# A change to a kernel

A Trainium2 kernel in raw Bass. Each change is traced through the code before it is run; then its result is given, and at the end why.

## The inputs

From the reference program:

~~~python
D_MODEL = 1024
BATCH = 1
SEQ = 512
DEPTH = 2
DEC_BATCH = 8
DEC_SEQ = 1
PAST_LEN = 1024
PAGE_SIZE = 128
SB_HEADS = 8
SB_HEAD_DIM = 64
D_SB = SB_HEADS * SB_HEAD_DIM
Q_BLOCK = 128
SB_BIAS_INIT = -7.0
POOL_WINDOWS = (2, 4, 8, 16)
N_POOL_GROUPS = len(POOL_WINDOWS)
D_POOL = D_MODEL // 2
POOL_GD = D_POOL // N_POOL_GROUPS
POOL_HIST = max(POOL_WINDOWS) - 1
D_CONV = D_MODEL
CONV_WIDTH = 31
CONV_HIST = CONV_WIDTH - 1
N_EXPERT_GROUPS = 4
EXPERTS_PER_GROUP = 4
N_EXPERTS = N_EXPERT_GROUPS * EXPERTS_PER_GROUP
TOP_K_IN_GROUP = 2
D_EXPERT = D_MODEL // 2
D_PLE = 256
N_AB_LAYERS = (DEPTH + 1) // 2
N_C_LAYERS = DEPTH // 2
EPS = 1e-6
kernel_name = 'stickbreak_pool_conformer_hmoe_decoder_step'
~~~

The reference program's inputs, by name, type and shape:

~~~text
x_prompt: float32 [1, 512, 1024]
x_sample: float32 [8, 1, 1024]
p_prompt: float32 [2, 1, 512, 256]
p_sample: float32 [2, 8, 1, 256]
cache_k: float32 [1, 80, 128, 8, 64]
cache_v: float32 [1, 80, 128, 8, 64]
state_pool: float32 [1, 8, 15, 512]
state_conv: float32 [1, 8, 30, 1024]
page_table: int32 [8, 8]
norm_mix: float32 [2, 1024]
norm_ffn: float32 [2, 1024]
norm_final: float32 [1024]
w_in_ab: float32 [1, 1024, 2048]
sb_bias: float32 [1, 8]
w_pool: float32 [1, 4, 128, 128]
pool_scale: float32 [1, 512]
w_out_ab: float32 [1, 1024, 1024]
w_in_c: float32 [1, 1024, 2048]
w_dw: float32 [1, 31, 1024]
b_dw: float32 [1, 1024]
ln_g_c: float32 [1, 1024]
ln_b_c: float32 [1, 1024]
w_out_c: float32 [1, 1024, 1024]
w_rg: float32 [2, 1024, 4]
b_rg: float32 [2, 4]
w_re: float32 [2, 1024, 16]
b_re: float32 [2, 16]
w_gate_e: float32 [2, 16, 1024, 512]
w_up_e: float32 [2, 16, 1024, 512]
w_down_e: float32 [2, 16, 512, 1024]
w_ple: float32 [2, 256, 1024]
w_ple_gate: float32 [2, 1024, 1024]
b_ple_gate: float32 [2, 1024]
g_ple_gate: float32 [2, 1024]
~~~

## The kernel

This version passes the check below. Parts that the changes do not touch are left out, as marked.

~~~python
from contextlib import ExitStack
import concourse.bass as bass
from concourse import mybir
ALU = mybir.AluOpType
ACT = mybir.ActivationFunctionType
F32 = mybir.dt.float32
R32 = mybir.dt.float32r
I32 = mybir.dt.int32
AX = mybir.AxisListType.X
P = 128
D = 1024
KT = D // P
TP, TS = 512, 8
T = TP + TS
HALF = T // 2
RT, NRT = 104, 5
SBH, DH = 8, 64
# ... lines 18 to 24 left out
CW, CHIST = 31, 30
NG, NPG = 4, 4
NE = NG * NPG
# ... lines 28 to 45 left out
G_MIX, G_FFN, G_FIN, B_DW, LN_G, LN_B, B_PG, G_PG, P_SC = 0, 16, 32, 40, 48, 56, 64, 80, 96
N_PRM = 100
# ... lines 48 to 52 left out
    for layer in range(2):
# ... lines 54 to 74 left out
def unit_before(n):
    return max((m for m in range(n) if SLOT[m] == SLOT[n]), default=None)
def dense_plan():
    order = [("x", i, "dve") for i in range(5)] + [("params", 0, "dve")]
# ... lines 79 to 85 stand in the diff
        order.extend(("pT", (layer, i), "act") for i in range(2))
        for m in range(KT):
            order.append(("pvalue", (layer, m), "dve"))
            if m >= 4:
                order.append(("combine", (layer, m - 4), "dve"))
        order.append(("combine", (layer, 4), "dve"))
    def ple(layer):
        order.append(("pgate", (layer, 0), "dve"))
        norm(2 if layer == 0 else 5)
        order.extend(("pgate", (layer, m), "dve") for m in range(1, KT))
    norm(0)
    order += [("q", m, "act") for m in range(4)] + [("qrow", 0, "act")]
    order += [("k", m, "act") for m in range(4)] + [("krow", i, "act") for i in range(3)]
# ... lines 99 to 105 stand in the diff
    order += [("chist", i, "dve") for i in range(2)]
    for m in range(KT):
        order += [("cg", m, "act"), ("ca", m, "dve")]
    order += [("crow", 0, "act"), ("csrow", 0, "act")]
    order += [("convp", CONV_DVE, "act")]
    for m in range(CONV_DVE, KT):
        order += [("convp", m + 1, "act")] if m + 1 < KT else []
# ... lines 113 to 119 stand in the diff
    order += [("y", i, "act") for i in range(5)]
    jobs, drains = {}, {"act": 0, "dve": 0}
    for n, (name, i, engine) in enumerate(order):
        drains[engine] += 1
        jobs[(name, i)] = (n, engine, drains[engine])
    return jobs
JOBS = dense_plan()
BY_NUMBER = sorted(JOBS.values())
def decoder_step(nc, a, out):
    with ExitStack() as ctx:
        def sb(name, shape, dt=F32):
            return ctx.enter_context(nc.sbuf_tensor(name, shape, dt))
        def sb_parts(name, shape):
            with nc.sbuf_tensor(name, shape, F32) as whole:
                pass
            parts = sb(name + "_parts", shape, R32)
            return whole, parts
        def sem(name):
            return ctx.enter_context(nc.semaphore(name))
# ... lines 139 to 142 left out
        ps = ctx.enter_context(nc.psum_tensor("ps", [P, 8, 512], F32))
        ps_flat = ps[:].rearrange("p a b -> p (a b)")
        def slot(n):
            return ps[:, 2 * (n % 4):2 * (n % 4) + 2, :]
        hT = sb("hT", [P, KT, T])
        xnT, xnT_r = sb_parts("xnT", [P, KT, T])
        slots = [sb_parts(f"ring{i}", [P, 4096]) for i in range(RING)]
        sq = sb("sq", [P, 2, 528])
        rms = sb("rms", [P, T])
        rstd = sb("rstd", [P, T])
        ident = sb("ident", [P, P])
        tri = sb("tri", [P, P])
        before = sb("before", [P, P])
        ones = sb("ones", [P, P])
        prm = sb("prm", [P, N_PRM])
        wdw = sb("wdw", [P, KT, CW])
        wpool = sb("wpool", [P, 4, P])
        eps = sb("eps", [P, 1])
        one = sb("one", [P, 1])
        sbb = sb("sbb", [P, SBH])
        cfix = sb("cfix", [P, 4, 16])
        tab_i = sb("tab_i", [P, 2, NE * BLK], I32)
        idx = sb("idx", [P, 2, 1], I32)
        flag = sb("flag", [1, 1], I32)
        extra = sb("extra", [1, 2, EXTRA], I32)
        wts = sb("wts", [RT, 2, NRT])
        w128 = sb("w128", [P, 2, 4])
        w8 = sb("w8", [TS, 2])
        page_of = sb("page_of", [P, TS], I32)
# ... lines 172 to 178 stand in the diff
                v = v.rearrange("p (a b) -> p a b", a=shape[0])
            if len(shape) == 3:
                v = v.rearrange("p (a b c) -> p a b c", a=shape[0], b=shape[1])
            return v
        class Arena:
            def __init__(self, at=0):
                self.at = at
            def __call__(self, *shape, rows=P):
# ... lines 187 to 191 left out
                v, self.parts = (shaped(t[0:rows, self.at - size:self.at], shape) for t in (arena, arena_r))
                return v
        ar = Arena()
# ... lines 195 to 198 left out
        ar = Arena()
        qT = ar(4, T)
        kT = ar(4, T)
        v_tok = ar(NRT, 512)
# ... lines 203 to 206 left out
        zs3 = [zs[:, 0, :], zs[:, 1, :], xnT[:, 4:KT, :].rearrange("p k t -> p (k t)")[:, 0:1280]]
        ar = Arena(spans)
        k_tok = ar(NRT, 512)
# ... lines 210 to 212 left out
        hist = ar(4, TS, HIST + 1)
        qbc = ar(2, 512)
        zz = ar(TS, KEYS, SBH)
        zl = ar(TS, KEYS, SBH)
# ... lines 217 to 223 stand in the diff
        xg = ar(GATHERS, D)
        xgT = ar(KT, CAP)
        xgT_r = ar.parts
        sil = ar(F)
# ... lines 228 to 230 left out
        yo = ar(2, D)
# ... lines 232 to 236 left out
        wr = ar(KT, 20)
        br = ar(20, rows=RT)
        lg = ar(NRT, 20, rows=RT)
        rs = ar(40, NRT * 4, rows=RT)
        m1 = ar(NRT, NG, NPG, rows=RT)
        m2 = ar(NRT, NG, NPG, rows=RT)
        mt = ar(NRT, NG, NPG, rows=RT)
        cnt = ar(NRT, NE, rows=RT)
        iot = ar(CAP, rows=RT)
        io16 = ar(NE, rows=RT)
        prio = ar(NPG, rows=RT)
        vals = ar(2, NRT, rows=RT)
# ... lines 249 to 253 left out
        high = [xnT_r[:].rearrange("p k t -> p (k t)")[:, q * HU:(q + 1) * HU] for q in range(2)]
        high += [arena_r[:, q * HU:(q + 1) * HU] for q in range(2)]
        ar = Arena(routing)
        p_tok = ar(4, DPLE)
# ... lines 258 to 263 stand in the diff
        y8 = shaped(arena[0:TS, ar.at:ar.at + 2 * D], (2, D))
        part = ar(512)
        rgate = ar(T)
        ar = Arena(4 * HU + 96)
        ar(KT, TP)
        gx_hi = ar.parts
        ar = Arena()
# ... lines 271 to 273 left out
        own_rows = ar(2, D)
        ch_rows = shaped(arena[0:120, ar.at:ar.at + 2 * D], (2, D))
# ... lines 276 to 283 left out
        ar = Arena()
# ... lines 285 to 293 left out
        s_drained = {"act": sem("s_drained_act"), "dve": sem("s_drained_dve")}
# ... lines 295 to 309 left out
        s_cs, s_turned, s_own = sem("s_cs"), sem("s_turned"), sem("s_own")
        s_zf, s_zs, s_ab, s_ln = sem("s_zf"), sem("s_zs"), sem("s_ab"), sem("s_ln")
        s_sp, s_spm, s_cf, s_dd = sem("s_sp"), sem("s_spm"), sem("s_cf"), sem("s_dd")
        s_we, s_wm, s_pv, s_ot = sem("s_we"), sem("s_wm"), sem("s_pv"), sem("s_ot")
        s_zv, s_za, s_zw, s_vo = sem("s_zv"), sem("s_za"), sem("s_zw"), sem("s_vo")
        s_part, s_rows = sem("s_part"), sem("s_rows")
# ... lines 316 to 321 stand in the diff
        s_xg = [sem(f"s_xg{i}") for i in range(GATHERS)]
        s_xtf, s_xt = sem("s_xtf"), sem("s_xt")
        s_sil, s_hid, s_htf, s_ht, s_y = sem("s_sil"), sem("s_hid"), sem("s_htf"), sem("s_ht"), sem("s_y")
# ... lines 325 to 327 left out
        s_yg = [sem(f"s_yg{i}") for i in range(NRT)]
# ... lines 329 to 343 left out
        s_acc, s_xc, s_lnx, s_silu = sem("s_acc"), sem("s_xc"), sem("s_lnx"), sem("s_silu")
# ... lines 345 to 350 left out
        def fill_wait(pe, name, i):
            n = JOBS[(name, i)][0]
            if n >= 4:
                _, engine, count = BY_NUMBER[n - 4]
                pe.wait_ge(s_drained[engine], count)
            return slot(n)
        def drain_wait(eng, name, i):
            n = JOBS[(name, i)][0]
            eng.wait_ge(s_filled, n + 1)
            return slot(n)
# ... lines 361 to 370 left out
        def h_wait(eng, upd, k):
            if upd == "x":
                eng.wait_ge(s_drained["dve"], JOBS[("x", 4)][2])
            elif upd[:3] == "ple":
                eng.wait_ge(s_h, 8 * int(upd[3]) + k + 1)
            else:
                job = ("combine", (int(upd[3]), 4)) if upd[:3] == "moe" else (upd, k)
                eng.wait_ge(s_drained["dve"], JOBS[job][2])
# ... lines 379 to 422 left out
        def _(sp):
# ... lines 424 to 432 left out
            sp.dma_start(x_tok[:, :, 0:D // 2], x_src[:, :, 0:D // 2]).then_inc(s_in, 16)
            sp.dma_start(x_tok[:, :, D // 2:D], x_src[:, :, D // 2:D]).then_inc(s_rest, 16)
# ... lines 435 to 454 left out
            for layer in range(2):
# ... lines 456 to 490 left out
                with sp.If(more > 0):
                    with sp.Fori(0, EXTRA) as n:
                        column = sp.value_load(extra[0:1, 0, bass.ds(n, 1)], min_val=0, max_val=NE * BLK - 1)
                        with sp.If(column > 0):
# ... lines 495 to 499 left out
                            sp.sem_inc(ov[layer]["spdone"], 1)
# ... lines 501 to 512 left out
        def _(pool):
# ... lines 514 to 521 left out
            def link(ins):
                steps[0] += 1
                ins.then_inc(s_pool, 1)
                pool.wait_ge(s_pool, steps[0])
            pool.iota(part_of[:], [[0, 1]], base=0, channel_multiplier=1).then_inc(s_part, 1)
            link(pool.memset(ones[:], 1.0))
            link(pool.memset(ident[:], 0.0))
            link(pool.affine_select(out=ident[:], in_=ident[:], compare_op=ALU.not_equal, fill=1.0, base=0,
                                    pattern=[[-1, P]], channel_multiplier=1))
            link(pool.affine_select(out=tri[:], in_=ones[:], compare_op=ALU.is_ge, fill=0.0, base=0,
                                    pattern=[[-1, P]], channel_multiplier=1))
            link(pool.affine_select(out=before[:], in_=ones[:], compare_op=ALU.is_gt, fill=0.0, base=0,
                                    pattern=[[1, P]], channel_multiplier=-1))
            link(pool.affine_select(out=after[:], in_=ones[:], compare_op=ALU.is_gt, fill=0.0, base=0,
                                    pattern=[[-1, P]], channel_multiplier=1))
# ... lines 537 to 543 stand in the diff
                           allow_small_or_imprecise_dtypes=True))
            pool.memset(idx[:], 0).then_inc(s_const, 1)
            cache = {kind: a[f"cache_{kind}"][0].rearrange("n (s f) h d -> (n s) (f h d)", f=KEYS) for kind in "kv"}
            def load_cache(kind, b):
# ... lines 548 to 590 left out
            for h in range(SBH):
# ... lines 592 to 597 left out
                if h == 3 or h == 4:
                    load_cache("v", 3 + h)
            mask_weights(SBH - 1)
            pool.wait_ge(s_out, 16 * n_out[0])
# ... lines 602 to 608 stand in the diff
                pool.dma_start(br[:, NG:20], a["b_re"][layer].partition_broadcast(RT)).then_inc(s_rin, 16)
                kw = dict(channel_multiplier=0, allow_small_or_imprecise_dtypes=True)
                link(pool.iota(iot, [[1, CAP]], base=0, **kw))
                link(pool.iota(io16, [[1, NE]], base=0, **kw))
                link(pool.iota(prio, [[-1, NPG]], base=NPG, **kw))
                link(pool.iota(vals, [[T, 2], [RT, NRT]], base=1, channel_multiplier=1,
# ... lines 615 to 620 stand in the diff
                                            bass.IndirectOffsetOnAxis(ap=tab_i[:, 0, e * BLK:e * BLK + 1], axis=0),
                                            bounds_check=last_token, oob_is_err=False).then_inc(s_xg[e % GATHERS], 16)
                def scatter(e):
                    pool.indirect_dma_start(y_rows[layer],
# ... lines 625 to 630 left out
                pool.wait_ge(s_rc, layer + 1)
# ... lines 632 to 676 left out
                pool.sem_inc(s_scattered, 1)
                if layer == 0:
# ... lines 679 to 682 left out
                    h_wait(pool, "ple0", KT - 1)
# ... lines 684 to 697 left out
        def _(act):
            steps = [0]
            def link(ins):
                steps[0] += 1
                ins.then_inc(s_act, 1)
                act.wait_ge(s_act, steps[0])
# ... lines 704 to 711 left out
            def copy_out(name, i, dst, src_of):
                s = drain_wait(act, name, i)
                nc.scalar.activation(dst, src_of(s), ACT.Copy).then_inc(s_drained["act"], 1)
            def halves(s):
                return s[:, :, 0:HALF]
            def square(q, k, src):
                if k >= 2:
                    act.wait_ge(s_sqadd, 8 * q + k - 1)
                nc.scalar.activation(sq[:, k % 2, 0:T], src[:, k, :], ACT.Square).then_inc(s_sq, 1)
            def norm(i, upd, squared=0):
                for k in range(squared, KT):
                    h_wait(act, upd, k)
                    square(i + (i > 3), k, hT)
                s = drain_wait(act, "norm", i)
                nc.scalar.activation(rms[:].rearrange("p (a b) -> p a b", a=2), halves(s), ACT.Sqrt,
                                     bias=eps[:], scale=MULT).then_inc(s_drained["act"], 1)
            act.wait_ge(s_const, 1)
            norm(0, "x")
            two = lambda t: t.rearrange("p (a b) -> p a b", a=2)
# ... lines 731 to 752 left out
            for h in range(SBH):
# ... lines 754 to 757 left out
                nc.scalar.activation(zb, z, ACT.Identity, bias=sbb[:, h:h + 1], scale=DH ** -0.5).then_inc(s_zs, 1)
                act.wait_ge(s_ab, h + 1)
                link(nc.scalar.activation(eb, eb, ACT.Exp))
                nc.scalar.activation(eb, eb, ACT.Ln, bias=one[:], scale=1.0).then_inc(s_ln, 1)
                if h:
                    weights(h - 1)
                if h == 0:
                    act.wait_ge(s_za, 1)
                    link(nc.scalar.activation(flat(zl), flat(zl), ACT.Exp))
                    nc.scalar.activation(flat(zl), flat(zl), ACT.Ln, bias=one[:], scale=1.0).then_inc(s_zw, 1)
                if h == 1:
                    act.wait_ge(s_za, 2)
# ... lines 770 to 779 stand in the diff
                    seen = (3 if par == 0 else 2) * layer + i // 2
# ... lines 781 to 787 stand in the diff
                    act.wait_ge(s_ri, 2 * layer + n + 1)
                    v = rs[:, 0, :] if n == 0 else rs[:, 1, 0:NRT]
                    nc.scalar.activation(v, v, ACT.Exp).then_inc(s_ro, 1)
                u0 = FIRST_EXPERT[layer]
                def high_part(hu0, j, free=True):
# ... lines 793 to 798 left out
                    nc.scalar.activation(high[hu0 % 4], unit(n)[:, at:at + HU], ACT.Copy).then_inc(s_hi, 1)
                def turn_tokens(e, base=NE * layer):
                    act.wait_ge(s_xtf, base + e + 1)
                    nc.scalar.activation(xgT_r, ps[:, 6:8, :].rearrange("p a (k c) -> p (a k) c", c=CAP),
                                         ACT.Copy).then_inc(s_xt, 1)
# ... lines 804 to 809 left out
                def expert_step(e0, j, last=False, base=NE * layer):
# ... lines 811 to 827 left out
                    nc.scalar.activation(hidT_r, ps[:, 4, :].rearrange("p (k c) -> p k c", c=CAP),
                                         ACT.Copy).then_inc(s_ht, 1)
                act.wait_ge(s_filled, JOBS[("rows", (layer, NRT - 1))][0] + 1)
# ... lines 831 to 849 left out
                with act.If(more > 0):
                    with act.Fori(0, EXTRA) as n:
                        column = act.value_load(extra[0:1, 0, bass.ds(n, 1)], min_val=0, max_val=NE * BLK - 1)
                        with act.If(column > 0):
                            act.wait_ge(o["xtf"], n + 1)
                            nc.scalar.activation(xgT, ps[:, 6:8, :].rearrange("p a (k c) -> p (a k) c", c=CAP),
                                                 ACT.Copy).then_inc(o["xt"], 1)
# ... lines 857 to 859 left out
                            nc.scalar.activation(hidT, ps[:, 4, :].rearrange("p (k c) -> p k c", c=CAP),
                                                 ACT.Copy).then_inc(o["ht"], 1)
                s = drain_wait(act, "pT", (layer, 0))
                nc.scalar.activation(pT[:, :, 0:TP], s, ACT.Copy).then_inc(s_drained["act"], 1)
                s = drain_wait(act, "pT", (layer, 1))
                nc.scalar.activation(pT[:, :, TP:T], s[:, 0, 0:16].rearrange("p (k c) -> p k c", k=2),
                                     ACT.Copy).then_inc(s_drained["act"], 1)
                def gate_high(q):
# ... lines 868 to 873 left out
                    nc.scalar.activation(hi, w, ACT.Copy).then_inc(s_whi, 1)
# ... lines 875 to 877 left out
                for i in range(4):
                    act.wait_ge(s_yg[i], 32 * (layer + 1))
                    nc.scalar.activation(y0[:, i * D:(i + 1) * D], y0[:, i * D:(i + 1) * D], ACT.Copy,
                                         scale=w128[:, 0, i:i + 1]).then_inc(s_ya, 1)
                act.wait_ge(s_yg[4], 16 * (layer + 1))
                nc.scalar.activation(y8[:, 0, :], y8[:, 0, :], ACT.Copy, scale=w8[:, 0:1]).then_inc(s_ya, 1)
                for k in range(KT):
                    h_wait(act, f"moe{layer}", k)
                    nc.scalar.activation(gx_hi[:, k, :], hT[:, k, 0:TP], ACT.Copy,
                                         scale=prm[:, G_PG + 8 * layer + k:G_PG + 8 * layer + k + 1]).then_inc(s_xhi, 1)
# ... lines 888 to 894 left out
                nc.scalar.activation(part, s[:, 1, :], ACT.Copy).then_inc(s_gpart, 1)
                norm(2 if layer == 0 else 5, f"moe{layer}", squared=KT)
                for m in range(KT):
                    if m == 4:
                        act.wait_ge(s_gpf, 2 * layer + 2)
                        s = slot(JOBS[("pgate", (layer, 4))][0])
                        nc.scalar.activation(part, s[:, 1, :], ACT.Copy).then_inc(s_gpart, 1)
# ... lines 902 to 907 left out
                    if m >= 2:
                        h_wait(act, f"ple{layer}", m - 2)
# ... lines 910 to 913 left out
                for m in range(KT):
                    s = drain_wait(act, "cg", m)
                    if m >= 2:
                        act.wait_ge(s_cu, m - 1)
                    nc.scalar.activation(two(csig[:, m % 2, :]), halves(s), ACT.Sigmoid).then_inc(s_drained["act"], 1)
# ... lines 919 to 921 left out
                def pair_weights(m):
                    k = m - CONV_DVE
                    for r in range(PAIRS):
# ... lines 925 to 927 left out
                        if r < PAIRS - 1:
                            nc.scalar.activation(diag[:, r, 64:P], fold64, ACT.Copy,
                                                 scale=wdw[:, m, 2 * r + 1:2 * r + 2]).then_inc(s_diag, 1)
                        else:
                            nc.scalar.activation(diag[:, r, 64:P], fold64, ACT.Copy, scale=0.0)
                            nc.scalar.activation(dlast[:, k, :], ident[:], ACT.Copy,
                                                 scale=wdw[:, m, CW - 1:CW]).then_inc(s_diag, 1)
                def pair_sums(m):
                    copy_out("convp", m, pairs[m % 2], lambda s: s)
                def folded(m):
                    s = drain_wait(act, "conv", m)
                    nc.scalar.activation(acc[:, m, 0:TP], s[:, 0, :], ACT.Identity,
                                         bias=prm[:, B_DW + m:B_DW + m + 1], scale=1.0).then_inc(s_drained["act"], 1)
# ... lines 941 to 948 left out
                s = drain_wait(act, "mean", 0)
                nc.scalar.activation(two(rms[:]), halves(s), ACT.Copy, scale=MULT).then_inc(s_drained["act"], 1)
# ... lines 951 to 953 left out
                s = drain_wait(act, "var", 0)
                nc.scalar.activation(two(rms[:]), halves(s), ACT.Sqrt, bias=eps[:], scale=MULT).then_inc(s_drained["act"], 1)
                for k in range(KT):
                    act.wait_ge(s_lnx, k + 1)
                    nc.scalar.activation(xnT[:, k, :], acc[:, k, :], ACT.Silu, bias=prm[:, LN_B + k:LN_B + k + 1],
                                         scale=prm[:, LN_G + k:LN_G + k + 1]).then_inc(s_silu, 1)
# ... lines 960 to 966 left out
        def _(dve):
            steps = [0]
            v = nc.vector
            def link(ins):
                steps[0] += 1
                ins.then_inc(s_dve, 1)
                dve.wait_ge(s_dve, steps[0])
            def halves(s):
                return s[:, :, 0:HALF]
            def two(t):
                return t.rearrange("p (a b) -> p a b", a=2)
            def add_square(q, k):
                if k:
                    dve.wait_ge(s_sq, 8 * q + k + 1)
                    if k >= 2:
                        dve.wait_ge(s_sqadd, 8 * q + k)
                    v.tensor_tensor(rstd[:], sq[:, 0, 0:T] if k == 1 else rstd[:], sq[:, k % 2, 0:T], ALU.add
                                    ).then_inc(s_sqadd, 2 if k == 1 else 1)
            def norm(i, upd, gain, added=0):
                for k in range(added, KT):
                    add_square(i + (i > 3), k)
                dve.wait_ge(s_drained["act"], JOBS[("norm", i)][2])
                link(v.reciprocal(rstd[:], rms[:]))
                for k in range(KT):
                    h_wait(dve, upd, k)
                    v.scalar_tensor_tensor(xnT[:, k, :], hT[:, k, :], prm[:, gain + k:gain + k + 1], rstd[:],
                                           ALU.mult, ALU.mult).then_inc(s_xn, 1)
# ... lines 994 to 997 left out
            v.tensor_tensor(cache_row[:], cache_row[:], part_of[:].broadcast_to([P, TS]), ALU.add).then_inc(s_rows, 1)
            for i in range(4):
                s = drain_wait(dve, "x", i)
                v.tensor_copy(hT[:, 2 * i:2 * i + 2, 0:TP], s).then_inc(s_drained["dve"], 1)
            s = drain_wait(dve, "x", 4)
            v.tensor_copy(hT[:, :, TP:T], s[:, 0, 0:KT * TS].rearrange("p (k c) -> p k c", k=KT)
                          ).then_inc(s_drained["dve"], 1)
            s = drain_wait(dve, "params", 0)
# ... lines 1006 to 1014 left out
            v.tensor_tensor(fold64, ident[:, 0:64], ident[:, 64:P], ALU.add).then_inc(s_fold, 1)
            norm(0, "x", G_MIX)
            def sum_keys(b):
# ... lines 1018 to 1021 left out
                v.tensor_tensor(keys, keys, qbc[:, b % 2, :].unsqueeze(1).broadcast_to([P, KEYS, 512]),
                                ALU.mult).then_inc(s_kq, 1)
                dve.wait_ge(s_kq, b + 1)
                v.tensor_reduce(zz[:, b, :, :].rearrange("p f h -> p (f h)"),
                                unit(n).rearrange("p (f c) -> p f c", c=DH), AX, ALU.add).then_inc(s_kused, 1)
# ... lines 1027 to 1042 left out
            s = drain_wait(dve, "urow", 0)
# ... lines 1044 to 1051 left out
            dve.sem_inc(s_pooled, 1)
# ... lines 1053 to 1057 left out
            def sample_logits():
# ... lines 1059 to 1061 left out
                v.scalar_tensor_tensor(flat(zl), flat(zz), -1.0, flat(zz), ALU.mult, ALU.min).then_inc(s_za, 1)
            def sample_sticks():
# ... lines 1064 to 1068 left out
                dve.sem_inc(s_zv, 1)
# ... lines 1070 to 1078 left out
            def attend_front(h):
# ... lines 1080 to 1083 left out
                v.scalar_tensor_tensor(eb, zb, -1.0, zb, ALU.mult, ALU.min).then_inc(s_ab, 1)
# ... lines 1085 to 1087 left out
                v.scalar_tensor_tensor(eb, zb, 0.0, eb, ALU.max, ALU.add).then_inc(s_sp, 1)
# ... lines 1089 to 1096 left out
            def attend_out(p):
                dve.wait_ge(s_pv, 2 * p + 2)
                v.tensor_copy(xnT[:, p, 0:TP], ps[:, 6, :]).then_inc(s_ot, 1)
            def sample_out(b):
# ... lines 1101 to 1103 left out
                v.tensor_copy(vo[:, b % 2, :], ps[:, 7, :]).then_inc(s_vo, 1)
# ... lines 1105 to 1112 left out
            attend_back(SBH - 1)
            sample_out(SBH - 2)
            sample_out(SBH - 1)
            attend_out(3)
            dve.wait_ge(s_turned, TS)
            own = ps_flat[:, 2816:2816 + 4 * TS * SBH].rearrange("p (j b h) -> p j b h", j=4, b=TS)
            for j in range(4):
                v.tensor_copy(xnT[0:64, j, TP:T], own[0:64, j, :, 2 * j])
                ins = v.tensor_copy(xnT[64:P, j, TP:T], own[64:P, j, :, 2 * j + 1])
            ins.then_inc(s_own, 1)
            for m in range(4):
                s = drain_wait(dve, "poolproj", m)
                v.tensor_scalar(two(xnT[:, 4 + m, :]), halves(s), prm[:, P_SC + m:P_SC + m + 1], None, ALU.mult
                                ).then_inc(s_drained["dve"], 1)
# ... lines 1127 to 1147 stand in the diff
                pr = prio.unsqueeze(1).broadcast_to([RT, NRT, 4])
                def first_max(x, top, hot, t):
                    link(v.tensor_reduce(top, x, AX, ALU.max))
                    link(v.tensor_tensor(t, x, b4(top), ALU.is_equal))
                    link(v.tensor_tensor(t, t, pr, ALU.mult))
# ... lines 1153 to 1156 left out
                goh = r20(3).unsqueeze(3).broadcast_to([RT, NRT, NG, NPG])
                for g in range(NG):
                    link(v.tensor_tensor(mt[:, :, g, :], lg[:, :, NG + 4 * g:NG + 4 * g + 4],
                                         b4(r20(3)[:, :, g]), ALU.mult))
                link(v.tensor_reduce(r20(5), mt.rearrange("p i g e -> p i e g"), AX, ALU.add))
# ... lines 1162 to 1164 left out
                v.tensor_tensor(rs[:, 1, 0:NRT], r5(10), r5(6), ALU.subtract).then_inc(s_ri, 1)
# ... lines 1166 to 1169 left out
                v.tensor_tensor(cnt, f16(m1), f16(m2), ALU.add).then_inc(s_cnt, 1)
                s = drain_wait(dve, "rank", layer)
# ... lines 1172 to 1179 left out
                dve.sem_inc(s_drained["dve"], 1)
# ... lines 1181 to 1199 left out
                s = drain_wait(dve, "table", layer)
# ... lines 1201 to 1208 left out
                dve.sem_inc(s_drained["dve"], 1)
                dve.sem_inc(s_tab, 1)
# ... lines 1211 to 1221 left out
                def hidden(e, base=NE * layer):
                    dve.wait_ge(s_hused, half_units("up", layer, e))
                    dve.wait_ge(s_sil, base + e + 1)
                    v.tensor_tensor(hid, sil, ps[:, 1, :], ALU.mult).then_inc(s_hid, 1)
# ... lines 1226 to 1263 left out
                dve.sem_inc(s_tab, 1)
# ... lines 1265 to 1272 left out
                with dve.If(more > 0):
                    with dve.Fori(0, EXTRA) as n:
                        column = dve.value_load(extra[0:1, 0, bass.ds(n, 1)], min_val=0, max_val=NE * BLK - 1)
                        with dve.If(column > 0):
                            dve.wait_ge(o["sil"], n + 1)
                            v.tensor_tensor(hid, sil, ps[:, 1, :], ALU.mult).then_inc(o["hid"], 1)
# ... lines 1279 to 1282 left out
                def weigh_second(i):
                    dve.wait_ge(s_ya, NRT * layer + i + 1)
                    if i < 4:
                        v.scalar_tensor_tensor(y0[:, i * D:(i + 1) * D], y1[:, i * D:(i + 1) * D], w128[:, 1, i:i + 1],
                                               y0[:, i * D:(i + 1) * D], ALU.mult, ALU.add).then_inc(s_yc, 1)
# ... lines 1288 to 1294 left out
                def gate_low_tokens(k):
                    dve.wait_ge(s_xhi, KT * layer + k + 1)
                    v.scalar_tensor_tensor(gate_low(layer)[:, k, :], hT[:, k, 0:TP],
                                           prm[:, G_PG + 8 * layer + k:G_PG + 8 * layer + k + 1],
                                           gx_hi[:, k, :].bitcast(F32), ALU.mult, ALU.subtract).then_inc(s_xn, 1)
                def gated(m):
# ... lines 1301 to 1303 left out
                    v.tensor_tensor(hT[:, m, :], hT[:, m, :], gv[:, m % 2, :], ALU.add).then_inc(s_h, 1)
                def add_block(i):
                    s = drain_wait(dve, "combine", (layer, i))
                    n = P if i < 4 else TS
                    h = hT[:, :, i * P:i * P + n]
                    v.tensor_tensor(h, h, s.rearrange("p a b -> p (a b)")[:, 0:KT * n].rearrange("p (k c) -> p k c", c=n),
                                    ALU.add).then_inc(s_drained["dve"], 1)
                link(v.memset(xs, 0.0))
                for m in range(KT):
                    s = drain_wait(dve, "pvalue", (layer, m))
                    v.tensor_copy(two(gvp[:, m, :]), halves(s)).then_inc(s_drained["dve"], 1)
# ... lines 1315 to 1323 left out
                v.tensor_tensor(xs[:, :, 0:TS], hT[:, :, TP:T], prm[:, G_PG + 8 * layer:G_PG + 8 * layer + KT].unsqueeze(2)
                                .broadcast_to([P, KT, TS]), ALU.mult).then_inc(s_xs, 1)
# ... lines 1326 to 1328 left out
                dve.wait_ge(s_drained["act"], JOBS[("norm", 2 if layer == 0 else 5)][2])
                link(v.reciprocal(rgate, rms[:]))
                for m in range(KT):
                    s = drain_wait(dve, "pgate", (layer, m))
# ... lines 1333 to 1345 left out
                for i in range(2):
                    s = drain_wait(dve, "chist", i)
# ... lines 1348 to 1354 left out
                def taps(first, last):
                    for n in range(first, last):
# ... lines 1357 to 1362 left out
                        if c == CW - 1:
                            dve.sem_inc(s_acc, 1)
# ... lines 1365 to 1370 left out
                for m in range(KT):
                    s = drain_wait(dve, "ca", m)
# ... lines 1373 to 1380 left out
                    dve.sem_inc(s_cu, 1)
# ... lines 1382 to 1386 left out
                for k in range(KT):
                    v.tensor_tensor(acc[:, k, :], acc[:, k, :], rms[:], ALU.subtract).then_inc(s_xc, 1)
                dve.wait_ge(s_drained["act"], JOBS[("var", 0)][2])
                link(v.reciprocal(rstd[:], rms[:]))
                for k in range(KT):
                    v.tensor_tensor(acc[:, k, :], acc[:, k, :], rstd[:], ALU.mult).then_inc(s_lnx, 1)
                for m in range(KT):
# ... lines 1394 to 1399 stand in the diff
            mm = nc.tensor.matmul
            def tr(dst, src, n):
                return nc.tensor.transpose(dst, src, ident[0:n, 0:n])
            def filled(ins):
                ins.then_inc(s_filled, 1)
            xn_seen = [0]
            def xn_wait(k):
                pe.wait_ge(s_xn, 8 * xn_seen[0] + k + 1)
            sq_seen = [0]
            def square_sums(name, i):
                s = fill_wait(pe, name, i)
                pe.wait_ge(s_sqadd, 8 * (sq_seen[0] + 1))
                for half in range(2):
                    ins = mm(s[:, half, 0:HALF], ones[:], rstd[:, half * HALF:(half + 1) * HALF], start=True, stop=True)
                filled(ins)
                sq_seen[0] += 1
            def channels(name, i, w, n, src=xnT, wait=None):
                s = fill_wait(pe, name, i)
# ... lines 1418 to 1425 left out
            for i in range(4):
                pe.wait_ge(*((s_in, 16) if i < 2 else (s_rest, 32)))
                s = fill_wait(pe, "x", i)
# ... lines 1429 to 1432 left out
            s = fill_wait(pe, "x", 4)
# ... lines 1434 to 1436 left out
            s = fill_wait(pe, "params", 0)
# ... lines 1438 to 1448 left out
            project("q", 0, wait=xn_wait)
            s = fill_wait(pe, "qrow", 0)
# ... lines 1451 to 1455 left out
            for i in range(3):
                s = fill_wait(pe, "krow", i)
# ... lines 1458 to 1466 left out
            s = fill_wait(pe, "srow", 0)
# ... lines 1468 to 1471 left out
            s = fill_wait(pe, "urow", 0)
# ... lines 1473 to 1479 left out
            for i in range(3):
                s = fill_wait(pe, "v", i)
# ... lines 1482 to 1526 left out
            def sample_values(b):
# ... lines 1528 to 1534 left out
                for f in range(KEYS):
                    g = 32 * (f % 4)
                    ins = mm(ps[g:g + SBH, 7, :], zz[:, b, f, :], rows[:, f, :], start=(f < 4), stop=(f >= 4))
                ins.then_inc(s_vused, 1)
            def turn_sample(b):
# ... lines 1540 to 1546 stand in the diff
                if h + 1 < SBH:
                    scores(h + 1)
                if h:
                    values(h - 1)
                sticks(h)
                if h == 0:
                    pe.wait_ge(s_zv, 1)
                    mm(ps[:, 7, 0:TS * SBH], after[:], zr[:, :, 0, :], start=True, stop=True
# ... lines 1555 to 1557 left out
            sample_values(SBH - 1)
            values(SBH - 1)
            pe.wait_ge(s_dd, SBH)
            turn_sample(SBH - 2)
            turn_sample(SBH - 1)
            pe.wait_ge(s_dd, SBH)
            pe.wait_ge(s_ot, 4)
            pe.wait_ge(s_zs, SBH)
            pe.wait_ge(s_own, 1)
            for m in range(4):
                channels("poolproj", m, wpool[:, m:m + 1, :], 1, src=up[:, m:m + 1, PAD:PAD + T])
            for c in range(2):
                n = UNIT[("w_out_ab", c)]
                unit_wait(pe, n)
                for m in range(4):
# ... lines 1573 to 1595 stand in the diff
                for i in range(NRT):
                    for src in range(i + 1):
                        ins = mm(s[0:RT, 0, i * NE:(i + 1) * NE],
                                 before[0:RT, 0:RT] if src == i else ones[0:RT, 0:RT], cnt[:, src, :],
                                 start=(src == 0), stop=(src == i))
                filled(ins)
                s = fill_wait(pe, "table", layer)
                pe.wait_ge(s_sel, layer + 1)
                for n in range(10):
                    mm(s[:, 0, 0:NE * BLK], sel_c[:, n, :], sel_b[:, n, :], start=(n == 0), stop=(n == 9))
                filled(mm(s[0:1, 1, 0:1], ones[0:RT, 0:1], rs[:, 17, 0:1], start=True, stop=True))
# ... lines 1607 to 1675 left out
                with pe.If(more > 0):
                    pe.wait_ge(s_y, NE * (layer + 1))
                    pe.wait_ge(s_hused, NHU * (layer + 1))
                    pe.sem_inc(o["eused"], 1)
                    with pe.Fori(0, EXTRA) as n:
                        column = pe.value_load(extra[0:1, 0, bass.ds(n, 1)], min_val=0, max_val=NE * BLK - 1)
                        with pe.If(column > 0):
# ... lines 1683 to 1705 left out
                            pe.sem_inc(o["eused"], 1)
                pe.wait_ge(s_y, NE * (layer + 1))
                s = fill_wait(pe, "pT", (layer, 0))
# ... lines 1709 to 1713 left out
                s = fill_wait(pe, "pT", (layer, 1))
# ... lines 1715 to 1722 left out
                def turn_rows(i):
                    s = fill_wait(pe, "combine", (layer, i))
                    pe.wait_ge(s_yc, NRT * layer + i + 1)
# ... lines 1726 to 1736 left out
                def gate_products(m):
                    s = fill_wait(pe, "pgate", (layer, m))
# ... lines 1739 to 1741 left out
                    for k in range(KT):
                        if not m:
                            xn_wait(k)
                        mm(s[:, 0, :], hi[:, k, cols], gx_hi[:, k, :], start=(k == 0), stop=False)
                        mm(s[:, 0, :], hi[:, k, cols], gate_low(layer)[:, k, :], start=False, stop=False)
                        mm(s[:, 0, :], lo[:, k, cols], gx_hi[:, k, :], start=False, stop=(k == KT - 1))
                    return s
                def gate_samples(s, c):
                    n = UNIT[("w_pg", layer, c)]
                    unit_wait(pe, n)
                    pe.wait_ge(s_xs, layer + 1)
                    for k in range(KT):
                        g = 32 * (k % 4)
                        ins = mm(s[g:g + 32, 1, :], xs[:, k, :], w_view(n)[:, k, :], start=(k < 4), stop=(k >= 4))
# ... lines 1756 to 1762 stand in the diff
                    second = gate_products(4 * c + 1)
                    fold_samples(first, 4 * c)
                    if not c:
                        square_sums("norm", 2 if layer == 0 else 5)
# ... lines 1767 to 1769 left out
                xn_seen[0] += 1
                if layer:
                    break
                square_sums("norm", 3)
                pe.wait_ge(s_cin, 32)
                for i in range(2):
                    s = fill_wait(pe, "chist", i)
# ... lines 1777 to 1781 left out
                for m in range(KT):
# ... lines 1783 to 1785 left out
                    channels("cg", m, w_view(ng)[:, :, cols], KT, wait=xn_wait)
# ... lines 1787 to 1790 left out
                s = fill_wait(pe, "crow", 0)
# ... lines 1792 to 1794 left out
                s = fill_wait(pe, "csrow", 0)
# ... lines 1796 to 1799 left out
                def pair_products(m):
                    k = m - CONV_DVE
                    s = fill_wait(pe, "convp", m)
# ... lines 1803 to 1811 left out
                    pe.sem_inc(s_filled, 1)
                def fold_pairs(m):
                    s = fill_wait(pe, "conv", m)
# ... lines 1815 to 1827 left out
                s = fill_wait(pe, "mean", 0)
                pe.wait_ge(s_acc, CONV_DVE - 1)
                for k in (*range(CONV_DVE - 1), *range(CONV_DVE, KT), CONV_DVE - 1):
                    if k >= CONV_DVE:
                        pe.wait_ge(s_drained["act"], JOBS[("conv", k)][2])
# ... lines 1833 to 1838 left out
                s = fill_wait(pe, "var", 0)
# ... lines 1840 to 1846 left out
                pe.sem_inc(s_filled, 1)
                sq_seen[0] += 1
                for c in range(2):
                    n = UNIT[("w_out_c", c)]
                    unit_wait(pe, n)
                    for m in range(4):
                        channels("woutc", 4 * c + m, w_view(n)[:, :, m * P:(m + 1) * P], KT,
                                 wait=lambda k: pe.wait_ge(s_silu, k + 1))
            square_sums("norm", 6)
            for i in range(5):
                s = fill_wait(pe, "y", i)
                rows = P if i < 4 else TS
                for k in range(KT):
                    xn_wait(k)
# ... lines 1861 to 1886 left out
~~~

## The check

Each version is built for the chip and then run in the instruction-level simulator with its race detector on. The run must end, and the outputs must be finite and agree with the reference within bounds. A version can fail by a data race, a semaphore race, a deadlock, NaN or inf, wrong values, a read of memory that it has not written, or a refusal by the build. The simulator fills memory that was never written with NaN and refuses most reads of bytes that still belong to an earlier tile.

## Change 1, to the kernel above

~~~diff
--- before.py
+++ after.py
@@ -79,7 +79,9 @@
     def norm(i):
         order.append(("norm", i, "act"))
     def moe(layer):
-        order.append(("logits", layer, "dve"))
+        order.append(("logits", layer, "act"))
+        norm(1 if layer == 0 else 4)
+        order.append(("turned", layer, "dve"))
         order.extend(("rows", (layer, i), "act") for i in range(NRT))
         order.append(("rank", layer, "dve"))
         order.append(("table", layer, "dve"))
@@ -99,7 +101,6 @@
     order += [("u", m, "act") for m in range(4)] + [("srow", 0, "act"), ("urow", 0, "dve")]
     order += [("v", i, "act") for i in range(3)]
     order += [("poolproj", m, "dve") for m in range(4)] + [("wout", m, "dve") for m in range(KT)]
-    norm(1)
     moe(0)
     ple(0)
     norm(3)
@@ -113,7 +114,6 @@
         order += [("conv", m, "act")]
     order += [("mean", 0, "act"), ("var", 0, "act")]
     order += [("woutc", m, "dve") for m in range(KT)]
-    norm(4)
     moe(1)
     ple(1)
     norm(6)
@@ -172,7 +172,7 @@
         part_of = sb("part_of", [P, 1], I32)
         cache_row = sb("cache_row", [P, TS], I32)
         after = sb("after", [P, P])
-        fold = sb("fold", [P, SBH])
+        fold = sb("fold", [P, NG + NE])
         arena, arena_r = sb_parts("arena", [P, 16100])
         def shaped(v, shape):
             if len(shape) == 2:
@@ -217,7 +217,10 @@
         zr = qbc.rearrange("p a (b f h) -> p (a b) f h", b=TS, f=KEYS)[:, 0:TS]
         vo = qbc
         ar = Arena()
-        xr = ar(2, D, rows=RT)
+        hg = shaped(arena[:, 0:KT * T], (KT, T))
+        xr = shaped(arena[0:RT, KT * T:KT * T + 2 * D], (2, D))
+        lparts = arena[:, 8864:8864 + T]
+        ar(2, D)
         sel_c = ar(10, CAP, rows=RT)
         sel_b = ar(10, NE * BLK, rows=RT)
         gvp = shaped(arena[:, ar.at:ar.at + KT * T], (KT, T))
@@ -258,6 +261,7 @@
         p_smp = ar(DPLE, rows=TS)
         pT = ar(2, T)
         xs = shaped(arena[:, ar.at:ar.at + KT * 32], (KT, 32))
+        wrg = xs
         ar = Arena()
         sig = ar(2, T)
         gv = ar(2, T)
@@ -316,6 +320,7 @@
         s_pooled, s_opool = sem("s_pooled"), sem("s_opool")
         s_rin = sem("s_rin")
         s_rc = sem("s_rc")
+        s_wrg, s_rtok, s_hg = sem("s_wrg"), sem("s_rtok"), sem("s_hg")
         s_cnt, s_sel, s_tab = sem("s_cnt"), sem("s_sel"), sem("s_tab")
         s_ri, s_ro = sem("s_ri"), sem("s_ro")
         s_xr = [sem(f"s_xr{i}") for i in range(2)]
@@ -537,7 +542,7 @@
             link(pool.memset(fold[:], 0.0))
             for g in range(4):
                 link(pool.affine_select(out=fold[:], in_=fold[:], compare_op=ALU.not_equal, fill=1.0, base=-32 * g,
-                                        pattern=[[-1, SBH]], channel_multiplier=1))
+                                        pattern=[[-1, NG + NE]], channel_multiplier=1))
             link(pool.memset(eps[:], EPS))
             link(pool.memset(one[:], 1.0))
             link(pool.iota(cfix[:], [[0, 4], [1, 16]], base=1, channel_multiplier=0,
@@ -602,7 +607,10 @@
             pool.wait_ge(s_vout, 32)
             for layer in range(2):
                 routed = 2 * layer
-                h_wait(pool, "wout" if layer == 0 else "woutc", KT - 1)
+                if layer == 0:
+                    pool.wait_ge(s_own, 1)
+                else:
+                    pool.wait_ge(s_drained["act"], JOBS[("conv", KT - 1)][2])
                 pool.dma_start(wr[:, :, 0:NG], a["w_rg"][layer].rearrange("(k p) c -> p k c", p=P)).then_inc(s_rin, 16)
                 pool.dma_start(wr[:, :, NG:20], a["w_re"][layer].rearrange("(k p) c -> p k c", p=P)).then_inc(s_rin, 16)
                 pool.dma_start(br[:, 0:NG], a["b_rg"][layer].partition_broadcast(RT)).then_inc(s_rin, 16)
@@ -615,6 +623,10 @@
                                allow_small_or_imprecise_dtypes=True))
                 for k, pattern, base in ((0, [[BLK, NE], [1, BLK - 1]], 1), (1, [[1, NE], [0, BLK - 1]], 0)):
                     link(pool.iota(beyond[:, k, :, :], pattern, base=base, **kw))
+                if layer == 0:
+                    pool.wait_ge(s_drained["dve"], JOBS[("poolproj", 3)][2])
+                else:
+                    pool.wait_ge(s_silu, KT)
                 pool.memset(xg, 0.0).then_inc(s_rc, 1)
                 def gather(e):
                     pool.indirect_dma_start(xg[:, e % GATHERS, :], None, x_rows[layer],
@@ -770,10 +782,17 @@
                     nc.scalar.activation(flat(zz), flat(zz), ACT.Exp).then_inc(s_zw, 1)
             weights(SBH - 1)
             act.wait_ge(s_vout, 32)
-            norm(1, "wout")
             for layer in range(2):
-                if layer:
-                    norm(4, "woutc")
+                upd, i = ("wout", 1) if layer == 0 else ("woutc", 4)
+                act.wait_ge(s_rc, layer + 1)
+                for k in range(KT):
+                    h_wait(act, upd, k)
+                    square(i + (i > 3), k, hT)
+                    nc.scalar.activation(hg[:, k, :], hT[:, k, :], ACT.Copy,
+                                         scale=prm[:, G_FFN + 8 * layer + k:G_FFN + 8 * layer + k + 1]).then_inc(s_hg, 1)
+                copy_out("logits", layer, two(lparts), halves)
+                norm(i, upd, squared=KT)
+                act.wait_ge(s_rtok, layer + 1)
                 for i in range(NRT):
                     s = drain_wait(act, "rows", (layer, i))
                     par = i % 2
@@ -781,7 +800,7 @@
                     if seen:
                         act.wait_ge(s_xr[par], 16 * seen)
                     nc.scalar.activation(xr[:, par, :].rearrange("p (a b) -> p a b", a=2), s[0:RT, :, :],
-                                         ACT.Copy).then_inc(s_drained["act"], 1)
+                                         ACT.Copy, scale=rs[:, 21, i:i + 1]).then_inc(s_drained["act"], 1)
                     act.wait_ge(s_drained["act"], JOBS[("rows", (layer, i))][2])
                     act.dma_start(x_rows[layer][i * RT:(i + 1) * RT, :], xr[:, par, :]).then_inc(s_xr[par], 16)
                 for n in range(2):
@@ -1127,21 +1146,31 @@
             def add_to_h(name, i, m):
                 s = drain_wait(dve, name, i)
                 v.tensor_tensor(two(hT[:, m, :]), two(hT[:, m, :]), halves(s), ALU.add).then_inc(s_drained["dve"], 1)
+            def router_weights(layer):
+                dve.wait_ge(s_rin, 64 * (layer + 1))
+                link(v.memset(wrg, 0.0))
+                gains = prm[:, G_FFN + 8 * layer:G_FFN + 8 * layer + KT]
+                v.tensor_tensor(wrg[:, :, 0:20], wr, gains.unsqueeze(2).broadcast_to([P, KT, 20]), ALU.mult
+                                ).then_inc(s_wrg, 1)
             for m in range(KT):
                 add_to_h("wout", m, m)
                 if m:
                     add_square(1, m - 1)
-            norm(1, "wout", G_FFN, added=KT - 1)
+                if m == 4:
+                    router_weights(0)
+            add_square(1, KT - 1)
             for layer in range(2):
-                if layer:
-                    norm(4, "woutc", G_FFN + 8, added=KT - 1)
-                dve.wait_ge(s_rin, 64 * (layer + 1))
                 dve.wait_ge(s_rc, layer + 1)
                 b4 = lambda t: t.unsqueeze(2).broadcast_to([RT, NRT, 4])
-                s = drain_wait(dve, "logits", layer)
-                v.tensor_tensor(lg, s[0:RT, 0, 0:100].rearrange("p (i c) -> p i c", c=20),
-                                br.unsqueeze(1).broadcast_to([RT, NRT, 20]), ALU.add).then_inc(s_drained["dve"], 1)
-                dve.wait_ge(s_drained["dve"], JOBS[("logits", layer)][2])
+                s = drain_wait(dve, "turned", layer)
+                raw = s[0:RT, 0, 0:NRT * 21].rearrange("p (i c) -> p i c", c=21)
+                link(v.reciprocal(rs[:, 21, 0:NRT], raw[:, :, 20]))
+                dve.sem_inc(s_rtok, 1)
+                link(v.tensor_tensor(lg, raw[:, :, 0:20], rs[:, 21, 0:NRT].unsqueeze(2).broadcast_to([RT, NRT, 20]),
+                                     ALU.mult))
+                v.tensor_tensor(lg, lg, br.unsqueeze(1).broadcast_to([RT, NRT, 20]), ALU.add
+                                ).then_inc(s_drained["dve"], 1)
+                dve.wait_ge(s_drained["dve"], JOBS[("turned", layer)][2])
                 gl = lg[:, :, 0:NG]
                 r5 = lambda n: rs[:, n, 0:NRT]
                 r20 = lambda n: rs[:, n, :].rearrange("p (i c) -> p i c", c=4)
@@ -1394,6 +1423,9 @@
                     add_to_h("woutc", m, m)
                     if m:
                         add_square(5, m - 1)
+                    if m == 4:
+                        router_weights(1)
+                add_square(5, KT - 1)
             norm(6, "ple1", G_FIN, added=KT - 3)
         @block.tensor
         def _(pe):
@@ -1540,7 +1572,7 @@
                 pe.wait_ge(s_vo, b + 1)
                 for j in range(4):
                     col = 2816 + (j * TS + b) * SBH
-                    ins = mm(ps_flat[:, col:col + SBH], vo[:, b % 2, j * P:(j + 1) * P], fold[:], start=True, stop=True)
+                    ins = mm(ps_flat[:, col:col + SBH], vo[:, b % 2, j * P:(j + 1) * P], fold[:, 0:SBH], start=True, stop=True)
                 ins.then_inc(s_turned, 1)
             scores(0)
             for h in range(SBH):
@@ -1573,23 +1605,32 @@
                     channels("wout", 4 * c + m, w_view(n)[:, :, m * P:(m + 1) * P], KT,
                              wait=(lambda k: pe.wait_ge(s_drained["dve"], JOBS[("poolproj", 3)][2]) if k == 4 else
                                    pe.wait_ge(s_own, 1)) if not c and not m else None)
-            square_sums("norm", 1)
             for layer in range(2):
-                if layer:
-                    square_sums("norm", 4)
                 s = fill_wait(pe, "logits", layer)
-                pe.wait_ge(s_rin, 64 * (layer + 1))
+                pe.wait_ge(s_wrg, layer + 1)
+                for first in (0, 4):
+                    h_wait(pe, "wout" if layer == 0 else "woutc", first + 3)
+                    for half in range(2):
+                        for k in range(first, first + 4):
+                            g = 32 * (k % 4)
+                            ins = mm(s[g:g + 32, half, 0:HALF], wrg[:, k, :], hT[:, k, half * HALF:(half + 1) * HALF],
+                                     start=(first == 0), stop=(first == 4))
+                filled(ins)
+                square_sums("norm", 1 if layer == 0 else 4)
+                s = fill_wait(pe, "turned", layer)
+                pe.wait_ge(s_drained["act"], JOBS[("logits", layer)][2])
                 for i in range(NRT):
-                    for k in range(KT):
-                        xn_wait(k)
-                        ins = mm(s[0:RT, 0, i * 20:(i + 1) * 20], xnT[:, k, i * RT:(i + 1) * RT], wr[:, k, :],
-                                 start=(k == 0), stop=(k == KT - 1))
+                    mm(s[0:RT, 0, i * 21:i * 21 + 20], lparts[:, i * RT:(i + 1) * RT], fold[:], start=True, stop=True)
+                pe.wait_ge(s_drained["act"], JOBS[("norm", 1 if layer == 0 else 4)][2])
+                for i in range(NRT):
+                    ins = mm(s[0:RT, 0, i * 21 + 20:i * 21 + 21], rms[:, i * RT:(i + 1) * RT], ident[:, 0:1],
+                             start=True, stop=True)
                 filled(ins)
-                xn_seen[0] += 1
                 for i in range(NRT):
                     s = fill_wait(pe, "rows", (layer, i))
+                    pe.wait_ge(s_hg, KT * (layer + 1))
                     for k in range(KT):
-                        ins = tr(s[0:RT, k // 4, (k % 4) * P:(k % 4 + 1) * P], xnT[:, k, i * RT:(i + 1) * RT], P)
+                        ins = tr(s[0:RT, k // 4, (k % 4) * P:(k % 4 + 1) * P], hg[:, k, i * RT:(i + 1) * RT], P)
                     filled(ins)
                 s = fill_wait(pe, "rank", layer)
                 pe.wait_ge(s_cnt, layer + 1)
@@ -1756,7 +1797,7 @@
                     ins.then_inc(s_gpf, 1)
                 def fold_samples(s, m):
                     pe.wait_ge(s_gpart, 2 * layer + m // 4 + 1)
-                    filled(mm(s[:, 1, 0:TS], part[:, (m % 4) * P:(m % 4 + 1) * P], fold[:], start=True, stop=True))
+                    filled(mm(s[:, 1, 0:TS], part[:, (m % 4) * P:(m % 4 + 1) * P], fold[:, 0:TS], start=True, stop=True))
                 for c in range(2):
                     first = gate_products(4 * c)
                     gate_samples(first, c)
~~~

### Trace

1. Hunks in order.
- `dense_plan`: jobs become logits (act), norm 1 or 4 (act), turned (dve), then rows, rank, table. The outer `norm(1)` and `norm(4)` go.
- `fold` widens to 20 columns.
- `hg` is arena 0..4160, `xr` 4160..6208 on rows 0..103, `lparts` 8864..9384. `ar(2, D)` still advances to 2048.
- `wrg` aliases `xs`. Semaphores `s_wrg`, `s_rtok`, `s_hg` are new.
- Pool: the fold pattern, earlier routing loads, and a second wait before the `xg` memset.
- ACT: squares plus `hg`, the `lparts` copy, rows scaled by `rs[:, 21, i]`.
- DVE: `router_weights`, no norm 1/4 write of `xnT`, and reciprocal, scale and bias on "turned".
- PE: `fold[:, 0:SBH]` and `fold[:, 0:TS]`, logits in quadrants, turned, rows from `hg`.

2. PSUM slots. Number the jobs w4=0, w5=1, w6=2, w7=3, L=4, N=5, Tu=6, R0=7, R1=8, R2=9, R3=10, R4=11, rank=12, table=13. `fill_wait` takes n-4: L waits w4, N w5, Tu w6, R0 w7, R1 L, R2 N, R3 Tu, R4 R0, rank R1, table R2. ACT drains L, N, R0 to R4 in that order; DVE drains w7, Tu, rank, table. Both match the plan, so the counts agree. Later jobs move by one slot in layer 0 and two in layer 1. Fixed banks `ps[:, 6:8]`, `ps[:, 1]` and `ps[:, 4]` hold expert products that need gathered rows, hence a drained table and written rows; those imply the earlier slots are empty. Before pT comes `pe.wait_ge(s_y, NE * (layer + 1))`. The expert lines themselves are left out.

3. Does a cycle arise? DVE at m=1 runs `add_square(1, 0)`, which does nothing; at m=2 it waits `s_sq` ≥ 10. ACT first waits `s_rc` ≥ 1, which Pool gives after `s_own` and poolproj 3; DVE finished both before wout. ACT k=2 waits `s_sqadd` ≥ 9, and `add_square(1, 1)` takes it to 10. At m=4 DVE has `add_square(1, 3)` (`s_sq` ≥ 12), then `s_rin` ≥ 64, met by four loads of 16. That raises `s_wrg`. DVE goes on to w7 while PE, at logits, waits w3 and then w7. After the loop `add_square(1, 7)` completes `s_sqadd` = 16, exactly what `square_sums("norm", 1)` wants. In layer 1, q=5 on both sides and Pool's `s_silu` ≥ 8 precedes ACT's `s_rc` ≥ 2; the silus come earlier on ACT. No cycle.

4. Logits arithmetic. For k=0..3 each product writes `s[g:g+32, half, 0:HALF]`, g=0,32,64,96, with start; k=4..7 stop. Do the starts erase each other? The Trainium skill's PSUM page says a first matmul clears the bits of the bank times the quadrants written, so each quadrant is its own group, and the halves lie in different banks. All 128 rows are written because `wrg` has 32 columns, 20..31 zeroed by the linked memset. The ACT copy of 128 rows therefore reads written data.

5. Turned. `fold` has a one where p - 32g - c = 0; with c < 20 < 32, each column gets exactly four. Thus `lparts[:, i*RT:(i+1)*RT].T @ fold` sums the quadrants into 104x20. Column 20 is `rms.T @ ident[:, 0:1]`, that is row 0 of `rms`, and the ones-product makes all rows equal. 5*21=105 columns fit a bank. PE waits for the logits drain before `lparts` and for the norm drain before `rms`. DVE takes the reciprocal, multiplies, then adds `br`, the right order for the bias. Each read-after-write has a `link`.

6. Rows. `hg` is h times the gain with `G_FFN + 8 * layer`; the ACT scale on partition p supplies 1/rms of token i*104+p. `s_rtok` rises after the linked reciprocal, and ACT waits for it. PE waits `s_hg` ≥ 8, then 16. Values equal the old normalized rows. Whether an unseen line uses `rs` row 21 cannot be read; the array has 40 rows.

7. Does `hg` collide with `sel_c` at 2048? CAP is 1024/8=128, so `sel_c` ends at 3328. Its visible users follow rank, and DVE's `drain_wait(dve, "rank", layer)` follows every row transpose on PE. The Trainium skill states that matmuls complete in program order, so `hg` is dead by then. `high[2]` and `high[3]` also sit at the arena's start, but ACT waits `s_filled` for the last rows job first.

8. `xr` lies over later tenants. BLK is not printed; with 520 tokens and 128 per block it would be five, `sel_b` would be 3328..4128 and `xg` would begin at 4128, overlapping `xr`. Is the zeroing of `xg` lost? ACT writes `hg` and `xr` only after `s_rc`, so the memset comes first and the leftovers are finite. Rows the gather skips already keep the preceding expert's data on later reuse of a buffer, so zero is not needed there. A gather reads the finished DRAM rows, which requires the `xr` DMAs to have landed; that wait is left out.

9. Earlier Pool writes. In layer 0 the routing loads follow `s_own`, after the attention reads, and the `xg` memset additionally follows poolproj 3, the last reader of `up`. In layer 1 the loads follow the drain of conv 7 and the memset the last silu. Could DVE taps still read bytes under `wr`? PE's mean order puts channel `CONV_DVE - 1` last, so the taps may outlast conv 7. The conv arena and `routing` are left out, so an overlap is not shown. The `xg` wait on silu covers `acc`.

10. `wrg` over `xs`: written after w4, read by logits on PE, and cleared again by `link(v.memset(xs, 0.0))` much later, past rank and table. `xs` begins 2320 elements after `routing` (1024+256+1040). The printed routing tables take 160+20+100+800+240+80+128+16+4+10=1558, and `beyond` would add 128; some left-out tables may follow.

11. Removed norm writes. Each dropped eight increments of `s_xn`, and PE drops the matching `xn_seen[0] += 1`, so the next pass, gate 0, expects 8+k+1 and gets it. `rstd` is next rewritten by norm 2, after DVE has seen turned, later than PE's read of it. `rms` is next written after norm 2 is filled, behind turned on PE. Both close.

12. Operands: reciprocal and multiply each take a single PSUM tensor; ACT scales are per-partition SBUF columns; fp32 matmul outputs stay within a bank. `fold` grows by 48 bytes per partition, and its printed uses are sliced to 8.

13. Weighing: nothing printed fails. The riskiest new access is `xr` and `hg` over the selection and gather buffers, closed by `act.wait_ge(s_rc, layer + 1)` and by the rank drain. The leftover doubt is a race in layer 1 between the routing loads and conv buffers not printed. The forecast is a pass.

Verdict before the run: it passes the check (chance of passing: 73 in 100).

### Result

The version passed the check. It also gave the right result on a Trainium2 chip.

## Why change 1 passed

A near version failed with a data race:

~~~text
RaceCondition: Single-core race (core 0)
WRITE(arena) without proper synchronization with prior op WRITE(arena) which is Pool instruction #125, but this WRITE is only synchronized with Pool instructions through #114.
Prior Instruction I-681 :  PL Memset wait:S[s_drained_dve]>=11 out=[dt.float32@arena_set+4128:[[16100, 128], [1, 3072]]] mode=Const constant=0  update:S[s_rc]++1
Current Instruction I-1203 : ACT Activation out=[dt.float32@arena_set+3640:[[16100, 128], [1, 520]]] in=[dt.float32@hT_set+3640:[[4160, 128], [1, 520]], 0, dt.float32@prm_set+23:[[100, 128], [1, 1]], 0] func=ActivationFunctionType.Copy  update:S[s_hg]++1
~~~

From that version to this one:

~~~diff
--- before.py
+++ after.py
@@ -785,4 +785,5 @@
             for layer in range(2):
                 upd, i = ("wout", 1) if layer == 0 else ("woutc", 4)
+                act.wait_ge(s_rc, layer + 1)
                 for k in range(KT):
                     h_wait(act, upd, k)
@@ -792,5 +793,4 @@
                 copy_out("logits", layer, two(lparts), halves)
                 norm(i, upd, squared=KT)
-                act.wait_ge(s_rc, layer + 1)
                 act.wait_ge(s_rtok, layer + 1)
                 for i in range(NRT):
~~~

The easiest place to break is the start of `xg`. Two-buffer `xr` space (2048), `sel_c` (1280) and `sel_b` (800) put `xg` at 4128, and the message's memset covers 4128 to 7200. The new `hg` is `arena[:, 0:KT * T]`, 0 to 4160. Its slice k=7 is 3640 to 4160, so it shares 32 elements with the memset; `xr` at 4160 to 6208 shares all of its range.

`act.wait_ge(s_rc, layer + 1)` ahead of the k loop keeps this right, because `pool.memset(xg, 0.0).then_inc(s_rc, 1)` raises `s_rc` on completion. The near version held the same wait after `norm(i, upd, squared=KT)`. That protected `xr` but not `hg`. Its message names this pair: the Pool Memset at 4128 (I-681) and the ACT Copy at 3640 (I-1203), synchronized with Pool only through #114 against #125. The ACT waits that came before, `h_wait` on wout and the square counts, did not order Pool's memset.

The rule is from the message: two writes of the same bytes need an order. The Trainium skill's overview agrees that unsynced engines sharing memory are a hazard. Moving the wait makes no cycle: in layer 0 Pool needs poolproj 3 and in layer 1 silu 8, both before this loop.

The trace in hindsight. The forecast was right. Step 8 decided it: "ACT writes `hg` and `xr` only after `s_rc`", restated in step 13 with the closing line. It named only `xr` as overlapping `xg`; the message shows that `hg` overlaps too, by 32 elements. Step 12 is false in "its printed uses are sliced to 8": the turned products take `fold[:]`, all 20 columns, as step 5 used. Step 8's guess of five for BLK is borne out by the message's 4128. Steps 6, 8, 9 and 10 left doubts on left-out lines: other use of `rs` row 21, the wait before a gather, the conv buffers under the routing loads, tables under `wrg`. The simulator run reported no fault from any of them, and a chip run gave the right result.

To carry over. When a new buffer is laid over an arena, compute its last slice against every neighbour's start, and check that the wait on a neighbour's initial memset stands before the first write of the new buffer, not merely before the later buffer that it used to guard.
